# A change to a kernel

A Trainium2 kernel in raw Bass. Each change is traced through the code before it is run; then its result is given, and at the end why.

## The inputs

From the reference program:

~~~python
D_MODEL = 1024
BATCH = 1
SEQ = 512
DEPTH = 1
GRID_W = 64
CTX_LEN = 256
D_FF = 2816
MACARON_WEIGHT = 0.5
S5_WIDTH = 512
S5_GROUP = 16
S5_GROUPS = S5_WIDTH // S5_GROUP
S5_STATE = 64
GLA_HEADS = 4
GLA_DK = 64
GLA_DV = 128
GLA_KEY = GLA_HEADS * GLA_DK
GLA_VAL = GLA_HEADS * GLA_DV
GLA_GATE_RANK = 16
GLA_GATE_NORM = 16.0
GLA_CHUNK = 64
N_DIR = 2
N_BRANCH = 2
N_MOD = 9
RMS_EPS = 1e-6
D_IN = S5_WIDTH + 2 * GLA_KEY + 2 * GLA_VAL + N_DIR * GLA_GATE_RANK + N_BRANCH * D_MODEL
kernel_name = 'hybrid_s5_gla_macaron_dit_layer'
f32 = jnp.float32
~~~

The reference program's inputs, by name, type and shape:

~~~text
x: float32 [1, 512, 1024]
c: float32 [1, 1024]
ctx: float32 [1, 256, 1024]
c_ctx: float32 [1024]
ada_w: float32 [1, 1024, 9216]
ada_b: float32 [1, 9216]
ffn1_norm: float32 [1, 1024]
ffn1_w_gate: float32 [1, 1024, 2816]
ffn1_w_up: float32 [1, 1024, 2816]
ffn1_w_down: float32 [1, 2816, 1024]
mix_norm: float32 [1, 1024]
w_in: float32 [1, 1024, 4128]
s5_lambda_re: float32 [1, 2, 32, 64]
s5_lambda_im: float32 [1, 2, 32, 64]
s5_log_dt: float32 [1, 2, 32]
s5_b_re: float32 [1, 2, 32, 64, 16]
s5_b_im: float32 [1, 2, 32, 64, 16]
s5_c_re: float32 [1, 2, 32, 16, 64]
s5_c_im: float32 [1, 2, 32, 16, 64]
s5_d: float32 [1, 512]
s5_glu_w: float32 [1, 512, 512]
s5_glu_b: float32 [1, 512]
s5_out: float32 [1, 512, 1024]
gla_gate_up: float32 [1, 2, 16, 256]
gla_gate_b: float32 [1, 2, 256]
gla_norm: float32 [1, 512]
gla_out: float32 [1, 512, 1024]
w_o: float32 [1, 1024, 1024]
ffn2_norm: float32 [1, 1024]
ffn2_w_gate: float32 [1, 1024, 2816]
ffn2_w_up: float32 [1, 1024, 2816]
ffn2_w_down: float32 [1, 2816, 1024]
final_norm: float32 [1024]
~~~

## The kernel

This version passes the check below. Parts that the changes do not touch are left out, as marked.

~~~python
from contextlib import ExitStack
import math
import numpy as np
import concourse.bass as bass
from concourse import mybir
F32 = mybir.dt.float32
F32R = mybir.dt.float32r
I32 = mybir.dt.int32
ALU = mybir.AluOpType
ACT = mybir.ActivationFunctionType
AX = mybir.AxisListType
P = 128
D = 1024
KD = D // P
FF = 2816
NL, NC = 512, 256
NT = NL + NC
# ... lines 18 to 22 left out
CH = 8
# ... lines 24 to 27 left out
RANK = 16
# ... lines 29 to 33 left out
SEG = 4
NSEG = FF // P // SEG
TAIL = FF // P - NSEG * SEG
# ... lines 37 to 43 stand in the diff
    for name, count in parts:
        table[name] = n
        n += count
# ... lines 47 to 58 stand in the diff
PI_3 = float(np.float32(TWO_PI - PI_1 - PI_2))
ROUND = 12582912.0
PI_MAX = 3.1415925
def build(nc, a, out):
# ... lines 63 to 69 left out
    def place(name, shape, dt, at=None):
        size = int(np.prod(shape[1:])) * 4
        off = top[0] if at is None else at
        t = nc.alloc_sbuf_tensor_at(name, shape, dt, offset=off)
        if at is None:
            top[0] += (size + 63) // 64 * 64
        assert off + size <= nc.sbuf_usable_end, (name, off + size)
        return t
    KB = 1024
    w_raw = place("w_raw", [P, SLOTS, 1024], F32)
    w_hi = place("w_hi", [P, SLOTS, 1024], F32R)
    w_lo = place("w_lo", [P, SLOTS, 1024], F32R)
    h_at = top[0]
    h_hi = place("h_hi", [P, KD, NT], F32R)
    h_lo = place("h_lo", [P, KD, NT], F32R)
# ... lines 85 to 87 left out
    ones = place("ones", [P, P], F32)
    vecs = place("vecs", [P, P], F32)
    vt = place("vt", [P, P], F32)
    mod = place("mod", [P, NADA, 2], F32)
    amul = place("amul", [P, 3, KD, 2], F32)
    cs = place("cs", [P, KD, 2], F32)
    eps = place("eps", [P, 1], F32)
# ... lines 95 to 104 left out
    act_hi = place("act_hi", [P, SEG, NT], F32R)
    act_lo = place("act_lo", [P, SEG, NT], F32R)
    silu = place("silu", [P, 2, NT], F32)
# ... lines 108 to 114 stand in the diff
        size = int(np.prod(shape[1:])) * 4
        t = place(name, shape, dt, at=m[0])
# ... lines 117 to 126 left out
    glr = mix("glr", [2 * RANK, NT])
# ... lines 128 to 186 left out
    def lat(j):
        return ps[:, 2 * (j % 4), :]
    def ctx_(j):
# ... lines 190 to 205 stand in the diff
        def sem(name):
            return es.enter_context(nc.semaphore(name))
        job_done = sem("job_done")
# ... lines 209 to 218 stand in the diff
        silu_c = sem("silu_c")
        cols_ok = sem("cols_ok")
        act_hi_ok = sem("act_hi_ok")
        act_lo_ok = sem("act_lo_ok")
        sq_ok = sem("sq_ok")
        ssq_ok = sem("ssq_ok")
        rms_ok = sem("rms_ok")
        rstd_ok = sem("rstd_ok")
        xn_ok = sem("xn_ok")
        h_hi_ok = sem("h_hi_ok")
        h_ok = sem("h_ok")
# ... lines 230 to 276 left out
        def wait_read(eng, j):
            if j >= 4:
                eng.wait_ge(slot_read[j % 4], j // 4)
        def was_read(eng, j):
            eng.wait_ge(slot_read[j % 4], j // 4 + 1)
        def is_done(eng, j):
            eng.wait_ge(job_done, j + 1)
        SHIFT, SCALE_, GATE = 0, 1, 2
        @block.sync
        def _(sp):
            def unit(n, src, view):
                s = n % 4 if isinstance(n, int) else None
                sp.wait_ge(w_split, n + 1)
# ... lines 290 to 307 stand in the diff
                wd_src = wd.rearrange("(k p) c -> p k c", p=P)
                def seg(i, tiles):
                    n = first + i * (2 * SEG + 4)
                    for v in range(2 * tiles):
                        s = (first + v) % 4
                        sp.wait_ge(w_split, n + v + 1)
# ... lines 314 to 324 stand in the diff
                        sp.dma_start(raw(s, tiles, 256), wd_src[:, bass.ds(i * SEG, tiles), 256 * v:256 * v + 256])\
                            .then_inc(w_here[s], 16)
                with sp.Fori(0, NSEG) as i:
                    seg(i, SEG)
                seg(NSEG, TAIL)
# ... lines 330 to 337 left out
            sp.wait_ge(xn_ok, 2 * KD)
            sp.dma_start(x_scr, x[:, :, 0:NL]).then_inc(x_spilled, 16)
# ... lines 340 to 369 left out
            for q in range(8):
                n = UNIT["merge"] + q
                c0 = 256 * (q // 2)
# ... lines 373 to 383 left out
            for q in range(8):
                n = UNIT["wo"] + q
                if q == 1:
                    is_done(sp, JOB["merge"] + 15)
                    sp.dma_start(x[:, :, 0:NL], x_scr).then_inc(x_back, 16)
                unit(n, w_o[:, :, P * q:P * q + P], raw(n % 4, KD, P))
            ffn(UNIT["ffn2"], "ffn2", False)
            for t in range(4):
                sp.wait_ge(outc_ok, t + 1)
                sp.dma_start(out[0, P * t:P * t + P, :], out_sb[:, t % 2, :]).then_inc(out_done[t % 2], 16)
            for s in range(2):
                sp.wait_ge(out_done[s], 32)
        @block.gpsimd
        def _(pool):
            pool.sem_inc(w_split, 4)
            pool.memset(ident[:, :], 0.0).then_inc(pool_own, 1)
            pool.memset(ones[:, :], 1.0).then_inc(consts, 1)
            pool.memset(eps[:, :], EPS).then_inc(consts, 1)
            pool.memset(halfpi[:, :], math.pi / 2).then_inc(consts, 1)
# ... lines 403 to 437 stand in the diff
                    pool.memset(tri[:, :, :], 1.0).then_inc(pool_own, 1)
# ... lines 439 to 442 left out
                                       pattern=[[1, P]], channel_multiplier=-1).then_inc(masks_ok, 1)
# ... lines 444 to 457 stand in the diff
                                             stop=(i == len(terms) - 1 and q == 2))
                return last
            def wv(s, k, c):
                return [w[:, s, 0:k * c].rearrange("p (k c) -> p k c", k=k) for w in (w_hi, w_lo)]
# ... lines 462 to 465 left out
            transpose(lat(JOB["vec"])[:, 0:P], vecs[:, :]).then_inc(job_done, 1)
# ... lines 467 to 470 left out
            transpose(lat(j)[:, DG:2 * DG], lam_in[:, 1, :]).then_inc(job_done, 1)
# ... lines 472 to 485 left out
            for b in range(8):
# ... lines 487 to 492 left out
                last.then_inc(job_done, 1)
# ... lines 494 to 497 left out
                for g in range(8):
                    o = (lat if g < 4 else ctx_)(j)[0:GC, P * (g % 4):P * (g % 4) + P]
                    last = pe.matmul(o, bb[:, 8 * b + g, :],
# ... lines 501 to 519 stand in the diff
                norm_count[0] += 1
                wait_read(pe, j)
                for q in range(nb):
                    c = slice(512 * q, min(512 * q + 512, n))
                    last = pe.matmul((lat, ctx_)[q](j)[:, 0:c.stop - c.start], ones[:, :], ssq[:, c],
# ... lines 525 to 542 stand in the diff
                            if two:
                                mv = [(h_hi[:, k, 384 * q:384 * q + 384], h_lo[:, k, 384 * q:384 * q + 384],
                                       (lat, ctx_)[q](j)[:, 0:384]) for q in range(2)]
# ... lines 546 to 566 stand in the diff
                        if v == 0:
                            pe.wait_ge(act_lo_ok, act_base + tiles + i * SEG)
                        wh, wl = wv(s, tiles, 256)
                        for q in range(2):
                            j = js.down(2 * v + q)
                            slot_free(j)
                            terms = []
                            for k in range(tiles):
                                mv = [(act_hi[:, k, 0:NL], act_lo[:, k, 0:NL], lat(j))]
                                if two:
# ... lines 577 to 597 stand in the diff
                    if t == 0:
                        pe.wait_ge(w_split, n + 8)
                    wait_read(pe, j)
                    terms = []
                    for k in range(KD):
                        s = (n + k // 2) % 4
# ... lines 604 to 612 stand in the diff
                    pe.wait_ge(w_split, n + t + 5)
                    wait_read(pe, j)
                    wh, wl = wv((n + t) % 4, KD, c)
                    terms = []
                    for k in range(KD):
                        mv = [(h_hi[:, k, 0:NL], h_lo[:, k, 0:NL], lat(j)[0:c, :])]
                        if toks == NT:
# ... lines 620 to 626 stand in the diff
            tall_jobs(UNIT["q"], JOB["q"], 2, NL)
            for b in range(8):
# ... lines 629 to 636 left out
                last.then_inc(job_done, 1)
# ... lines 638 to 668 left out
            for b in range(8):
# ... lines 670 to 672 left out
                for q in range(4):
                    g = 4 * b + q
                    o = lat(j)[0:LCH, P * q:P * q + P]
                    c0 = NC // CH
# ... lines 677 to 683 left out
            for c in range(4):
# ... lines 685 to 691 left out
                last.then_inc(job_done, 1)
            pe.wait_ge(yl_ok, 4)
            for q in range(2):
                n = UNIT["glu"] + q
                pe.wait_ge(w_split, n + 5)
                wh, wl = wv(n % 4, 4, 256)
                for h in range(2):
                    j = JOB["glu"] + 2 * q + h
# ... lines 700 to 706 stand in the diff
                for d in range(2):
# ... lines 708 to 712 left out
                    last.then_inc(job_done, 1)
# ... lines 714 to 719 left out
                    last.then_inc(job_done, 1)
# ... lines 721 to 762 left out
            for c in range(4):
# ... lines 764 to 767 left out
                last.then_inc(job_done, 1)
            pe.wait_ge(yb_ok, 4)
            pe.wait_ge(yal_ok, 4)
            for q in range(8):
                n = UNIT["merge"] + q
                pe.wait_ge(w_split, n + 5)
                wh, wl = wv(n % 4, 4, 256)
                yh, yl = ((ya_hi, ya_lo), (yb_hi, yb_lo))[q % 2]
                for h in range(2):
                    j = JOB["merge"] + 2 * q + h
# ... lines 778 to 784 stand in the diff
                pe.wait_ge(w_split, n + 5)
                wait_read(pe, j)
# ... lines 787 to 796 stand in the diff
                j = JOB["out"] + t
                wait_read(pe, j)
                for k in range(KD):
                    last = transpose((lat if k < 4 else ctx_)(j)[:, P * (k % 4):P * (k % 4) + P],
                                     x[:, k, P * t:P * t + P])
                last.then_inc(job_done, 1)
        @block.scalar
        def _(act):
            own = [0]
            def link(ins):
                own[0] += 1
                ins.then_inc(act_own, 1)
                act.wait_ge(act_own, own[0])
# ... lines 810 to 837 left out
            for v, row in enumerate((104, 112)):
                ins = act.activation(cs[:, :, v], vt[:, row:row + 8], ACT.Silu)
# ... lines 840 to 843 left out
            for h in range(2):
                j = JOB["ct"] + h
                is_done(act, j)
                act.activation(cm[:, 32 * h:32 * h + 32, :].rearrange("p g c -> p (g c)"), lat(j), ACT.Copy,
                               scale=1.0).then_inc(s5_act, 1)
# ... lines 849 to 858 left out
            for b in range(8):
# ... lines 860 to 863 left out
                act.activation(bt_sb[:, 0, :, :].rearrange("p (h g) c -> p h (g c)", h=2), both(j, 512), ACT.Copy)\
                    .then_inc(slot_read[j % 4], 1)
# ... lines 866 to 875 left out
            def norm(q, j, n):
                for k in range(KD):
# ... lines 878 to 895 stand in the diff
                    act.wait_ge(xn_ok, KD * q + k + 1)
# ... lines 897 to 923 stand in the diff
            for s in range(CH):
                j = JOB["u"] + s
                is_done(act, j)
                act.activation(u_tok[:, :, s, :], lat(j)[0:NCH, :].rearrange("p (g c) -> p g c", c=GC), ACT.Copy)\
                    .then_inc(slot_read[j % 4], 1)
            act.wait_ge(gla_c, 1)
            for d in range(2):
                act.dma_start(gate_up[RANK * d:RANK * d + RANK, d, :], a["gla_gate_up"][0, d]).then_inc(small_in, 16)
# ... lines 932 to 935 left out
            def evac_tokens(j, dst, n, rows, scale=1.0):
                is_done(act, j)
                ins = act.activation(w_major(dst[:, 0:NL]), row_major(lat(j)[0:rows, :]), ACT.Copy, scale=scale)
                if n == NT:
                    ins = act.activation(dst[:, NL:NT], ctx_(j)[0:rows, 0:NC], ACT.Copy)
# ... lines 941 to 1007 left out
            for ti in range(2):
                for d in range(2):
# ... lines 1010 to 1012 left out
                    dst = g_a[:, :].rearrange("p (b c) -> p b c", b=2)
# ... lines 1014 to 1038 left out
                for t in range(4):
                    is_done(act, j)
                    act.activation(o_sb[:, t, 2 * DV * ti:2 * DV * ti + 2 * DV], lat(j)[:, 0:2 * DV], ACT.Copy)\
                        .then_inc(slot_read[j % 4], 1)
                    was_read(act, j)
                    act.sem_inc(o_ok, 1)
                    j += 1
            act.wait_ge(o_rs, 1)
            act.activation(oms[:, :], oms[:, :], ACT.Sqrt, bias=eps[:, :], scale=1.0 / DV).then_inc(o_rs, 1)
            for c in range(4):
                j = JOB["ybt"] + c
                was_read(act, j)
                act.activation(yb_hi[:, c, :], r_sb[:, c, :], ACT.Copy).then_inc(ybh_ok, 1)
            for t in range(KD):
# ... lines 1053 to 1059 stand in the diff
                is_done(act, j)
                if t >= 2:
                    act.wait_ge(out_done[t % 2], 16)
                act.activation(out_sb[:, t % 2, :].rearrange("p (b c) -> p b c", b=2), both(j, 512), ACT.Copy)\
                    .then_inc(slot_read[j % 4], 1)
                was_read(act, j)
                act.sem_inc(outc_ok, 1)
        @block.vector
        def _(dve):
            own = [0]
            def link(ins):
                own[0] += 1
                ins.then_inc(dve_own, 1)
                dve.wait_ge(dve_own, own[0])
            TT, TS, STT = dve.tensor_tensor, dve.tensor_scalar, dve.scalar_tensor_tensor
# ... lines 1075 to 1142 left out
                dve.sem_inc(slot_read[(JOB["ct"] + h) % 4], 1)
            for b in range(8):
# ... lines 1145 to 1171 left out
                for half in range(2):
                    gh = slice(g0 + 4 * half, g0 + 4 * half + 4)
                    src = (lat, ctx_)[half](j)[0:GC, :].rearrange("p (g t c) -> p g t c", g=4, c=GC)
                    if fwd:
                        ins = dve.tensor_copy(kf[:, gh, 7:15, :], src)
                    else:
                        dve.tensor_copy(kf[:, gh, 0:7, :], src[:, :, 0:7, :])
                        ins = TT(kf[:, gh, 7, :], src[:, :, 7, :], kf[:, gh, 7, :], ALU.add)
                ins.then_inc(slot_read[j % 4], 1)
                was_read(dve, j)
            tmp = ptmp[0:GC, :, :, :].rearrange("p a b c -> p (a b c)")[:, 0:G * GC].rearrange("p (g c) -> p g c", g=G)
# ... lines 1183 to 1207 stand in the diff
                    for k in range(KD):
                        STT(x[:, k, 0:n], x[:, k, 0:n], vt[:, 96 + k:97 + k], rstd[:, 0:n], ALU.mult, ALU.mult)\
                            .then_inc(fin_ok, 1)
                    return
# ... lines 1212 to 1250 stand in the diff
                            dst, sl = (t[:, f_ % 2, :].rearrange("p (b c) -> p b c", b=2) for t in (gu, silu))
# ... lines 1252 to 1267 stand in the diff
                        g = 24 * q + 16 + k
                        ins = STT(x[:, k, 0:NL], lat(j), mod[:, g, 0:1], x[:, k, 0:NL], ALU.mult, ALU.add)
                        if n == NT:
# ... lines 1271 to 1280 stand in the diff
            scale_cols(2, 88)
            norm(1, JOB["norm1"], NT)
            for q in range(4):
                was_read(dve, JOB["xs"] + 12 + q)
            def step(jj, count, first=False):
# ... lines 1286 to 1289 left out
                if not first:
                    dve.wait_ge(scan_step, count)
# ... lines 1292 to 1299 left out
            with dve.Fori(0, 31) as i:
                for q in range(3):
                    jj = i * 3 + (2 + q)
                    count = i * 15 + (5 + 5 * q)
# ... lines 1304 to 1415 left out
            for t in range(KD):
# ... lines 1417 to 1422 left out
                TT(mt[:, t % 2, 0, :], lat(ja), gates[:, t % 2, 0, :], ALU.mult).then_inc(slot_read[ja % 4], 1)
                is_done(dve, jb)
                TT(mt[:, t % 2, 1, :], lat(jb), gates[:, t % 2, 1, :], ALU.mult).then_inc(slot_read[jb % 4], 1)
                was_read(dve, ja)
                was_read(dve, jb)
                TT(mt[:, t % 2, 2, :], mt[:, t % 2, 0, :], mt[:, t % 2, 1, :], ALU.add).then_inc(m32_ok, 1)
                dve.wait_ge(m32_ok, t + 1)
                dve.wait_ge(mh_ok, t + 1)
                TT(m_lo[:, t, :], mt[:, t % 2, 2, :], m_hi[:, t, :].bitcast(F32), ALU.subtract).then_inc(m_ok, 1)
            dve.wait_ge(x_back, 16)
            for k in range(KD):
                j = JOB["wo"] + k
# ... lines 1435 to 1440 stand in the diff
_INS = ['x', 'c', 'ctx', 'c_ctx', 'ada_w', 'ada_b', 'ffn1_norm', 'ffn1_w_gate', 'ffn1_w_up', 'ffn1_w_down', 'mix_norm',
        'w_in', 's5_lambda_re', 's5_lambda_im', 's5_log_dt', 's5_b_re', 's5_b_im', 's5_c_re', 's5_c_im', 's5_d',
# ... lines 1443 to 1459 left out
~~~

## The check

Each version is built for the chip and then run in the instruction-level simulator with its race detector on. The run must end, and the outputs must be finite and agree with the reference within bounds. A version can fail by a data race, a semaphore race, a deadlock, NaN or inf, wrong values, a read of memory that it has not written, or a refusal by the build. The simulator fills memory that was never written with NaN and refuses most reads of bytes that still belong to an earlier tile.

## Change 1, to the kernel above

~~~diff
--- before.py
+++ after.py
@@ -37,7 +37,10 @@
 SLOTS = 4
 FFN_UNITS = NSEG * (2 * SEG + 4) + 2 * TAIL + 4
 FFN_JOBS = NSEG * (2 * SEG + KD) + 2 * TAIL + KD
-ADA_JOBS = 2 * (SEG * NSEG + TAIL)
+ADA_START = 3
+ADA_RING = 4
+JSEG = 2 * SEG + KD
+USEG = 2 * SEG + 4
 UNIT, JOB = {}, {}
 def _number(table, parts):
     n = 0
@@ -47,12 +50,25 @@
     table["end"] = n
 _number(UNIT, [("ffn1", FFN_UNITS), ("u", 4), ("glr", 1), ("k", 2), ("q", 2), ("v", 4), ("r", 4), ("ga", 8),
                ("gb", 8), ("glu", 2), ("merge", 8), ("wo", 8), ("ffn2", FFN_UNITS)])
-_number(JOB, [("vec", 1), ("lam", 1), ("ct", 2), ("x", KD), ("prep", 16), ("ada", 1), ("norm0", 1), ("ffn1", FFN_JOBS + ADA_JOBS),
+_number(JOB, [("vec", 1), ("lam", 1), ("ct", 2), ("x", KD), ("prep", 16), ("ada", ADA_START), ("norm0", 1), ("ffn1", FFN_JOBS),
               ("norm1", 1), ("u", CH), ("glr", 1), ("k", 2), ("q", 2), ("ut", 8), ("xs", 16), ("v", 4), ("vt", 6), ("r", 4),
               ("ga", 8), ("gb", 8), ("y", 8), ("yt", 4), ("glu", 4), ("gla", 32), ("ybt", 4), ("merge", 16),
               ("wo", KD), ("norm2", 1), ("ffn2", FFN_JOBS), ("norm3", 1), ("out", 4)])
 NADA = 9 * KD
-ADA0 = 2 * KD
+def last_user(n):
+    for name in ("glr", "k", "q", "v", "r", "ga", "gb", "wo"):
+        if UNIT[name] <= n < UNIT[name] + {"glr": 1, "k": 2, "q": 2, "v": 4, "r": 4}.get(name, 8):
+            return JOB[name] + n - UNIT[name]
+    for name in ("glu", "merge"):
+        if UNIT[name] <= n < UNIT[name] + {"glu": 2, "merge": 8}[name]:
+            return JOB[name] + 2 * (n - UNIT[name]) + 1
+    if UNIT["u"] <= n < UNIT["u"] + 4:
+        return JOB["u"] + CH - 1
+    for name in ("ffn1", "ffn2"):
+        v = n - UNIT[name] - NSEG * USEG
+        if 0 <= v < 2 * TAIL + 4:
+            return JOB[name] + NSEG * JSEG + (v if v < 2 * TAIL else 2 * TAIL + 2 * (v - 2 * TAIL) + 1)
+    raise ValueError(n)
 TWO_PI = 2 * math.pi
 PI_1 = 6.28125
 PI_2 = float(np.float32(np.round((TWO_PI - PI_1) * 2**20) / 2**20))
@@ -108,7 +124,8 @@
     gu = place("gu", [P, 2, NT], F32)
     ssq = place("ssq", [P, NT], F32)
     rstd = place("rstd", [P, NT], F32)
-    ada_w = place("ada_w", [P, 2, 1024], F32)
+    ada_w = place("ada_w", [P, ADA_RING, D], F32)
+    ada_acc = place("ada_acc", [P, 2, D], F32)
     ffn_end = top[0]
     m = [scratch_at]
     def mix(name, shape, dt=F32):
@@ -190,16 +207,14 @@
         return ps[:, 2 * (j % 4) + 1, :]
     def both(j, n):
         return ps[:, 2 * (j % 4):2 * (j % 4) + 2, 0:n]
-    def ada_cols(j, n):
-        return lat(j)[:, 0:2 * n].rearrange("p (t v) -> p t v", v=2)
+    def ada_cols(j, c0=0):
+        return lat(j)[:, c0:c0 + 2 * KD].rearrange("p (t v) -> p t v", v=2)
+    ADA_COL = 384
     class Seg:
-        def __init__(self, jobs, tiles, ada):
-            self.jobs, self.step = jobs, 2 if ada else 1
-            self.down0 = 2 * tiles * self.step
+        def __init__(self, jobs, tiles):
+            self.jobs, self.down0 = jobs, 2 * tiles
         def gu(self, v):
-            return self.jobs + v * self.step
-        def ada(self, v):
-            return self.jobs + v * self.step + 1
+            return self.jobs + v
         def down(self, k):
             return self.jobs + self.down0 + k
     with ExitStack() as es:
@@ -209,10 +224,9 @@
         slot_read = [sem(f"slot_read{s}") for s in range(4)]
         w_here = [sem(f"w_here{s}") for s in range(4)]
         w_split = sem("w_split")
-        w_used = sem("w_used")
         hi_made = sem("hi_made")
-        ada_here = [sem(f"ada_here{s}") for s in range(2)]
-        ada_used = sem("ada_used")
+        ada_here = [sem(f"ada_here{s}") for s in range(ADA_RING)]
+        acc_ok = sem("acc_ok")
         consts = sem("consts")
         small_in = sem("small_in")
         x_landed = sem("x_landed")
@@ -290,18 +304,20 @@
                 sp.dma_start(view, src).then_inc(w_here[s], 16)
             def raw(s, k, c):
                 return w_raw[:, s, 0:k * c].rearrange("p (k c) -> p k c", k=k)
-            def ada_tile(t, s):
-                sp.wait_ge(ada_used, t + 1)
-                sp.dma_start(ada_w[:, s, :].rearrange("p (k c) -> p k c", k=KD),
-                             a["ada_w"][0].rearrange("(k p) c -> p k c", p=P)[:, :, bass.ds(t * P, P)])\
+            def ada_tile(g, k):
+                s = k % ADA_RING
+                if not isinstance(g, int) or KD * g + k >= ADA_RING:
+                    sp.wait_ge(acc_ok, g * 16 + (2 * (k - ADA_RING) + 2))
+                sp.dma_start(ada_w[:, s, :], a["ada_w"][0][P * k:P * k + P, bass.ds(g * D, D)])\
                     .then_inc(ada_here[s], 16)
             for t in range(4):
                 sp.dma_start(x_in[:, t, :], a["x"][0, P * t:P * t + P, :]).then_inc(x_landed, 16)
             for t in range(2):
                 sp.dma_start(x_in[:, 4 + t, :], a["ctx"][0, P * t:P * t + P, :]).then_inc(x_landed, 16)
+            for g in range(ADA_START):
+                for k in range(KD):
+                    ada_tile(g, k)
             sp.wait_ge(k_out, 16)
-            for t in range(ADA0):
-                ada_tile(t, t % 2)
             def ffn(first, pre, with_ada):
                 wg, wu, wd = (a[f"{pre}_{w}"][0] for w in ("w_gate", "w_up", "w_down"))
                 gu_src = [w.rearrange("(k p) c -> p k c", p=P) for w in (wg, wu)]
@@ -314,11 +330,8 @@
                         sp.dma_start(raw(s, KD, P), gu_src[v % 2][:, :, bass.ds(i * (SEG * P) + (v // 2) * P, P)])\
                             .then_inc(w_here[s], 16)
                         if with_ada:
-                            if tiles == SEG:
-                                ada_tile(i * 8 + (ADA0 + v), v % 2)
-                            else:
-                                for q in range(4):
-                                    ada_tile(ADA0 + 8 * NSEG + 4 * v + q, q % 2)
+                            for k in range(KD * v // (2 * tiles), KD * (v + 1) // (2 * tiles)):
+                                ada_tile(i + ADA_START, k)
                     for v in range(4):
                         s = (first + v) % 4
                         sp.wait_ge(w_split, n + 2 * tiles + v + 1)
@@ -403,35 +416,35 @@
             pool.wait_ge(pool_own, 1)
             pool.affine_select(out=ident[:, :], in_=ident[:, :], compare_op=ALU.not_equal, fill=1.0, base=0,
                                pattern=[[-1, P]], channel_multiplier=1).then_inc(consts, 1)
-            def split(n, s, cols):
-                pool.wait_ge(w_here[s], 16 * ((s_use(n)) + 1))
-                pool.wait_ge(w_used, n + 1)
+            def parts(s, cols, made):
                 pool.tensor_scalar(w_hi[:, s, 0:cols], w_raw[:, s, 0:cols], 1.0, 1.0, ALU.mult, ALU.mult)\
                     .then_inc(hi_made, 1)
-                pool.wait_ge(hi_made, n + 1)
+                pool.wait_ge(hi_made, made)
                 pool.tensor_tensor(w_lo[:, s, 0:cols], w_raw[:, s, 0:cols], w_hi[:, s, 0:cols].bitcast(F32),
                                    ALU.subtract).then_inc(w_split, 1)
-            def s_use(n):
-                return n // 4
-            def ffn(first):
-                with pool.Fori(0, (FFN_UNITS - 4) // 4) as i:
-                    for v in range(4):
-                        s = (first + v) % 4
-                        pool.wait_ge(w_here[s], i * 16 + 16 * ((first + v) // 4 + 1))
-                        pool.wait_ge(w_used, i * 4 + (first + v + 1))
+            def split(n, cols):
+                pool.wait_ge(w_here[n % 4], 16 * (n // 4 + 1))
+                is_done(pool, last_user(n - 4))
+                parts(n % 4, cols, n + 1)
+            def ffn(units, jobs):
+                with pool.Fori(0, NSEG) as i:
+                    for v in range(USEG):
+                        n = units + v
+                        user = jobs + (v - 4 if v >= 4 and v - 4 < 2 * SEG else 2 * SEG + 2 * v + 1 - JSEG)
+                        pool.wait_ge(w_here[n % 4], i * (4 * USEG) + 16 * (n // 4 + 1))
+                        pool.wait_ge(job_done, i * JSEG + (user + 1))
                         pool.sem_inc(slot_taken, 1)
-                        pool.tensor_scalar(w_hi[:, s, :], w_raw[:, s, :], 1.0, 1.0, ALU.mult, ALU.mult)\
-                            .then_inc(hi_made, 1)
-                        pool.wait_ge(hi_made, i * 4 + (first + v + 1))
-                        pool.tensor_tensor(w_lo[:, s, :], w_raw[:, s, :], w_hi[:, s, :].bitcast(F32),
-                                           ALU.subtract).then_inc(w_split, 1)
-                for v in range(FFN_UNITS - 4, FFN_UNITS):
-                    split(first + v, (first + v) % 4, TAIL * 256)
+                        parts(n % 4, 1024, i * USEG + (n + 1))
+                for v in range(2 * TAIL + 4):
+                    n = units + NSEG * USEG + v
+                    pool.wait_ge(w_here[n % 4], 16 * (n // 4 + 1))
+                    is_done(pool, jobs + NSEG * JSEG + (v - 4 if v >= 4 else 2 * v + 1 - KD))
+                    parts(n % 4, 1024 if v < 2 * TAIL else TAIL * 256, n + 1)
             pool.wait_ge(k_out, 16)
-            ffn(UNIT["ffn1"])
+            ffn(UNIT["ffn1"], JOB["ffn1"])
             n = UNIT["u"]
             while n < UNIT["ffn2"]:
-                split(n, n % 4, 8 * 2 * RANK if n == UNIT["glr"] else 1024)
+                split(n, 8 * 2 * RANK if n == UNIT["glr"] else 1024)
                 if n == UNIT["u"] + 3:
                     pool.wait_ge(h_ok, 2 * KD)
                     pool.memset(zmask[:, :], 1.0).then_inc(pool_own, 1)
@@ -444,14 +457,15 @@
                     pool.affine_select(out=tri[:, 1, :], in_=tri[:, 1, :], compare_op=ALU.is_ge, fill=0.0, base=0,
                                        pattern=[[-1, P]], channel_multiplier=1).then_inc(masks_ok, 1)
                 n += 1
-            ffn(UNIT["ffn2"])
+            is_done(pool, JOB["wo"] + 5)
+            ffn(UNIT["ffn2"], JOB["ffn2"])
         @block.tensor
         def _(pe):
-            pe.sem_inc(w_used, 4)
-            pe.sem_inc(ada_used, 2)
-            def split_mm(terms, check=True):
+            def split_mm(terms, k_wait=None):
                 last = None
                 for i, (sh, sl, moving) in enumerate(terms):
+                    if k_wait is not None:
+                        pe.wait_ge(h_ok, k_wait + i + 1)
                     for q, (st, part) in enumerate(((sl, 0), (sh, 1), (sh, 0))):
                         for mv in moving:
                             last = pe.matmul(mv[2], st, mv[part], start=(i == 0 and q == 0),
@@ -501,19 +515,17 @@
                                      cp[:, b % 2, g, lag0:lag0 + 8, :].rearrange("p s c -> p (s c)"),
                                      start=True, stop=True)
                 last.then_inc(job_done, 1)
-            def ada_tile(o, s, here):
-                pe.wait_ge(ada_here[s], here)
-                for k in range(KD):
-                    last = pe.matmul(o, ada_w[:, s, P * k:P * k + P], cs[:, k, :],
-                                     start=(k == 0), stop=(k == KD - 1))
-                last.then_inc(ada_used, 1)
-            pe.wait_ge(silu_c, 1)
-            j = JOB["ada"]
-            wait_read(pe, j)
-            for t in range(ADA0):
-                ada_tile(ada_cols(j, ADA0)[:, t, :], t % 2, 16 * (t // 2 + 1))
-            pe.wait_ge(ada_used, 2 + ADA0)
-            pe.sem_inc(job_done, 1)
+            def ada_sums(cols):
+                for t in range(KD):
+                    for v in range(2):
+                        last = pe.matmul(cols[:, t, v:v + 1], ada_acc[:, v, P * t:P * t + P], ones[:, 0:1],
+                                         start=True, stop=True)
+                return last
+            for g in range(ADA_START):
+                j = JOB["ada"] + g
+                pe.wait_ge(acc_ok, 16 * (g + 1))
+                wait_read(pe, j)
+                ada_sums(ada_cols(j)).then_inc(job_done, 1)
             def norm_sum(j, n):
                 nb = 1 if n == NL else 2
                 pe.wait_ge(ssq_ok, norm_count[0] * KD + KD)
@@ -525,18 +537,20 @@
                                      start=True, stop=True)
                 last.then_inc(job_done, 1)
             norm_count = [0]
-            def ffn(units, jobs, n, h_value, with_ada, act_base):
+            def ffn(units, jobs, n, norms, act_base):
                 two = n == NT
                 def seg(i, tiles):
-                    un = units + i * (2 * SEG + 4)
-                    js = Seg(jobs, tiles, with_ada)
-                    jseg = (2 * SEG * js.step + KD)
+                    un = units + i * USEG
+                    js = Seg(jobs, tiles)
                     def slot_free(j):
-                        pe.wait_ge(slot_read[j % 4], j // 4 + i * (jseg // 4))
+                        pe.wait_ge(slot_read[j % 4], j // 4 + i * (JSEG // 4))
                     for v in range(2 * tiles):
                         s, j = (units + v) % 4, js.gu(v)
                         pe.wait_ge(w_split, un + (v + 5))
                         slot_free(j)
+                        if two and v == 2 * tiles - 1:
+                            pe.wait_ge(acc_ok, i * 16 + 16 * (ADA_START + 1))
+                            ada_sums(ada_cols(j, ADA_COL))
                         wh, wl = wv(s, KD, P)
                         terms = []
                         for k in range(KD):
@@ -546,21 +560,7 @@
                             else:
                                 mv = [(h_hi[:, k, 0:NL], h_lo[:, k, 0:NL], lat(j))]
                             terms.append((wh[:, k, :], wl[:, k, :], mv))
-                        split_mm(terms).then_inc(job_done, 1)
-                        pe.wait_ge(job_done, (j + 1) + i * jseg)
-                        pe.sem_inc(w_used, 1)
-                        if with_ada:
-                            j = js.ada(v)
-                            slot_free(j)
-                            if tiles == SEG:
-                                ada_tile(ada_cols(j, 1)[:, 0, :], v % 2, i * 64 + 16 * ((ADA0 + v) // 2 + 1))
-                            else:
-                                for q in range(4):
-                                    t = ADA0 + 8 * NSEG + 4 * v + q
-                                    ada_tile(ada_cols(j, 4)[:, q, :], q % 2, 16 * (t // 2 + 1))
-                            done = (2 + ADA0 + v + 1 + i * 8) if tiles == SEG else 2 + ADA0 + 8 * NSEG + 4 * v + 4
-                            pe.wait_ge(ada_used, done)
-                            pe.sem_inc(job_done, 1)
+                        split_mm(terms, KD * norms if v == 0 else None).then_inc(job_done, 1)
                     for v in range(4):
                         s = (units + 2 * tiles + v) % 4
                         pe.wait_ge(w_split, un + (2 * tiles + v + 5))
@@ -577,21 +577,14 @@
                                     mv.append((act_hi[:, k, NL:NT], act_lo[:, k, NL:NT], ctx_(j)[:, 0:NC]))
                                 terms.append((wh[:, k, P * q:P * q + P], wl[:, k, P * q:P * q + P], mv))
                             split_mm(terms).then_inc(job_done, 1)
-                        pe.wait_ge(job_done, (j + 1) + i * jseg)
-                        pe.sem_inc(w_used, 1)
                 with pe.Fori(0, NSEG) as i:
                     seg(i, SEG)
                 seg(NSEG, TAIL)
             norm_sum(JOB["norm0"], NT)
-            pe.wait_ge(h_ok, KD)
-            ffn(UNIT["ffn1"], JOB["ffn1"], NT, None, True, 0)
+            ffn(UNIT["ffn1"], JOB["ffn1"], NT, 0, 0)
             norm_sum(JOB["norm1"], NT)
-            pe.wait_ge(h_ok, 2 * KD)
             def hview(t, k, cols):
                 return t[:, k, :][:, cols]
-            def used(n, j):
-                is_done(pe, j)
-                pe.sem_inc(w_used, 1)
             def wide_jobs(n, j0, count, cols, rows):
                 for t in range(count):
                     j = j0 + t
@@ -604,9 +597,7 @@
                         mv = [(w_hi[:, s, 512 * (k % 2):512 * (k % 2) + 512], w_lo[:, s, 512 * (k % 2):512 * (k % 2) + 512],
                                lat(j)[0:rows, :])]
                         terms.append((cols(h_hi, k, t), cols(h_lo, k, t), mv))
-                    split_mm(terms).then_inc(job_done, 1)
-                is_done(pe, j0 + count - 1)
-                pe.sem_inc(w_used, 4)
+                    split_mm(terms, KD if t == 0 else None).then_inc(job_done, 1)
             def tall_jobs(n, j0, count, toks, c=P):
                 for t in range(count):
                     j = j0 + t
@@ -620,7 +611,6 @@
                             mv.append((h_hi[:, k, NL:NT], h_lo[:, k, NL:NT], ctx_(j)[0:c, 0:NC]))
                         terms.append((wh[:, k, :], wl[:, k, :], mv))
                     split_mm(terms).then_inc(job_done, 1)
-                    used(n + t, j)
             wide_jobs(UNIT["u"], JOB["u"], CH, lambda h, k, t: h[:, k, t:NT:CH], NCH)
             tall_jobs(UNIT["glr"], JOB["glr"], 1, NT, 2 * RANK)
             tall_jobs(UNIT["k"], JOB["k"], 2, NT)
@@ -700,7 +690,6 @@
                     wait_read(pe, j)
                     split_mm([(wh[:, k, P * h:P * h + P], wl[:, k, P * h:P * h + P],
                                [(y_hi[:, k, :], y_lo[:, k, :], lat(j))]) for k in range(4)]).then_inc(job_done, 1)
-                used(n, j)
             pe.wait_ge(small_in, 16 * 22)
             j = JOB["gla"]
             for ti in range(2):
@@ -778,7 +767,6 @@
                     wait_read(pe, j)
                     split_mm([(wh[:, k, P * h:P * h + P], wl[:, k, P * h:P * h + P],
                                [(yh[:, k, :], yl[:, k, :], lat(j))]) for k in range(4)]).then_inc(job_done, 1)
-                used(n, j)
             pe.wait_ge(m_ok, KD)
             for q in range(KD):
                 n, j = UNIT["wo"] + q, JOB["wo"] + q
@@ -787,10 +775,8 @@
                 wh, wl = wv(n % 4, KD, P)
                 split_mm([(wh[:, k, :], wl[:, k, :], [(m_hi[:, k, :], m_lo[:, k, :], lat(j))])
                           for k in range(KD)]).then_inc(job_done, 1)
-                used(n, j)
             norm_sum(JOB["norm2"], NL)
-            pe.wait_ge(h_ok, 3 * KD)
-            ffn(UNIT["ffn2"], JOB["ffn2"], NL, None, False, FF // P)
+            ffn(UNIT["ffn2"], JOB["ffn2"], NL, 2, FF // P)
             norm_sum(JOB["norm3"], NL)
             pe.wait_ge(fin_ok, KD)
             for t in range(4):
@@ -878,18 +864,15 @@
                     if q == 0:
                         was_read(act, JOB["x"] + k)
                     else:
-                        was_read(act, (JOB["ffn1"] + FFN_JOBS + ADA_JOBS - KD, JOB["wo"], JOB["ffn2"] + FFN_JOBS - KD)[q - 1] + k)
+                        was_read(act, (JOB["ffn1"] + FFN_JOBS - KD, JOB["wo"], JOB["ffn2"] + FFN_JOBS - KD)[q - 1] + k)
                     if k >= 2 or q:
                         act.wait_ge(ssq_ok, KD * q + k - 1)
                     act.activation(silu[:, k % 2, 0:n], x[:, k, 0:n], ACT.Square).then_inc(sq_ok, 1)
                 is_done(act, j)
+                ins = act.activation(rstd[:, 0:NL], lat(j), ACT.Sqrt, bias=eps[:, :], scale=1.0 / D)
                 if n == NT:
-                    act.activation(rstd[:, 0:NL], lat(j), ACT.Sqrt, bias=eps[:, :], scale=1.0 / D)
-                    act.activation(rstd[:, NL:NT], ctx_(j)[:, 0:NC], ACT.Sqrt, bias=eps[:, :], scale=1.0 / D)\
-                        .then_inc(slot_read[j % 4], 1)
-                else:
-                    act.activation(rstd[:, 0:NL], lat(j), ACT.Sqrt, bias=eps[:, :], scale=1.0 / D)\
-                        .then_inc(slot_read[j % 4], 1)
+                    ins = act.activation(rstd[:, NL:NT], ctx_(j)[:, 0:NC], ACT.Sqrt, bias=eps[:, :], scale=1.0 / D)
+                ins.then_inc(slot_read[j % 4], 1)
                 if q == 3:
                     return
                 for k in range(KD):
@@ -897,27 +880,26 @@
                     parts = [(slice(0, NL), 0)] + ([(slice(NL, NT), 1)] if n == NT else [])
                     for c, v in parts:
                         ins = act.activation(h_hi[:, k, c], gu[:, k % 2, c], ACT.Identity,
-                                             bias=mod[:, 24 * q + k, v:v + 1], scale=amul[:, q, k, v:v + 1])
+                                             bias=mod[:, 24 * q + k, v:v + 1])
                     ins.then_inc(h_hi_ok, 1)
-            def ffn(jobs, n, ada):
+            def ffn(jobs, n):
                 def seg(i, tiles):
-                    js = Seg(jobs, tiles, ada)
-                    jseg = 2 * SEG * js.step + KD
+                    js = Seg(jobs, tiles)
                     for f in range(tiles):
                         jg, ju = js.gu(2 * f), js.gu(2 * f + 1)
                         dst, src = silu[:, f % 2, 0:n], lat(jg)
                         if n == NT:
                             dst, src = dst.rearrange("p (b c) -> p b c", b=2), both(jg, 384)
-                        act.wait_ge(job_done, (jg + 1) + i * jseg)
+                        act.wait_ge(job_done, (jg + 1) + i * JSEG)
                         act.activation(dst, src, ACT.Silu).then_inc(slot_read[jg % 4], 1)
-                        act.wait_ge(slot_read[ju % 4], (ju // 4 + 1) + i * (jseg // 4))
+                        act.wait_ge(slot_read[ju % 4], (ju // 4 + 1) + i * (JSEG // 4))
                         act.activation(act_hi[:, f, 0:n], gu[:, f % 2, 0:n], ACT.Copy).then_inc(act_hi_ok, 1)
                 with act.Fori(0, NSEG) as i:
                     seg(i, SEG)
                 seg(NSEG, TAIL)
             act.wait_ge(cols_ok, 1)
             norm(0, JOB["norm0"], NT)
-            ffn(JOB["ffn1"], NT, True)
+            ffn(JOB["ffn1"], NT)
             act.wait_ge(cols_ok, 2)
             norm(1, JOB["norm1"], NT)
             act.wait_ge(h_ok, 2 * KD)
@@ -1053,7 +1035,7 @@
                 act.wait_ge(m32_ok, t + 1)
                 act.activation(m_hi[:, t, :], mt[:, t % 2, 2, :], ACT.Copy).then_inc(mh_ok, 1)
             norm(2, JOB["norm2"], NL)
-            ffn(JOB["ffn2"], NL, False)
+            ffn(JOB["ffn2"], NL)
             norm(3, JOB["norm3"], NL)
             for t in range(4):
                 j = JOB["out"] + t
@@ -1183,25 +1165,43 @@
             link(TT(tmp, dg5[:, :].unsqueeze(2).to_broadcast([GC, G, GC]),
                     ident[0:GC, 0:GC].unsqueeze(1).to_broadcast([GC, G, GC]), ALU.mult))
             TT(kf[:, :, 7, :], kf[:, :, 7, :], tmp, ALU.add).then_inc(k_ok, 1)
-            def ada_batch(j, dst, nt, b_cols):
-                TT(dst, ada_cols(j, nt), b_cols.unsqueeze(2).to_broadcast([P, nt, 2]), ALU.add)\
-                    .then_inc(slot_read[j % 4], 1)
+            def ada_add(g, k):
+                s = k % ADA_RING
+                dve.wait_ge(ada_here[s], g * (16 * KD // ADA_RING) + 16 * (k // ADA_RING + 1))
+                for v in range(2):
+                    if k == 0:
+                        TS(ada_acc[:, v, :], ada_w[:, s, :], cs[:, k, v:v + 1], None, ALU.mult).then_inc(acc_ok, 1)
+                    else:
+                        dve.wait_ge(acc_ok, g * 16 + (2 * k + v - 1))
+                        STT(ada_acc[:, v, :], ada_w[:, s, :], cs[:, k, v:v + 1], ada_acc[:, v, :],
+                            ALU.mult, ALU.add).then_inc(acc_ok, 1)
+            def ada_bias(cols, t):
+                return TT(mod[:, t, :], cols, vt[:, t].unsqueeze(2).to_broadcast([P, KD, 2]), ALU.add)
             def scale_cols(q, g_row):
                 STT(amul[:, q, :, :], mod[:, 24 * q + 8:24 * q + 16, :], 1.0,
                     vt[:, g_row:g_row + 8].unsqueeze(2).to_broadcast([P, 8, 2]), ALU.add, ALU.mult).then_inc(cols_ok, 1)
             dve.wait_ge(silu_c, 1)
-            is_done(dve, JOB["ada"])
-            ada_batch(JOB["ada"], mod[:, 0:ADA0, :], ADA0, vt[:, 0:ADA0])
-            was_read(dve, JOB["ada"])
+            for g in range(ADA_START):
+                if g:
+                    is_done(dve, JOB["ada"] + g - 1)
+                for k in range(KD):
+                    ada_add(g, k)
+                if g:
+                    ada_bias(ada_cols(JOB["ada"] + g - 1), slice(KD * (g - 1), KD * g))\
+                        .then_inc(slot_read[(JOB["ada"] + g - 1) % 4], 1)
+            j = JOB["ada"] + ADA_START - 1
+            is_done(dve, j)
+            ada_bias(ada_cols(j), slice(KD * (ADA_START - 1), KD * ADA_START)).then_inc(slot_read[j % 4], 1)
+            was_read(dve, j)
             scale_cols(0, 72)
+            def add_square(q, k, n):
+                dve.wait_ge(sq_ok, KD * q + k + 1)
+                if k == 0:
+                    dve.tensor_copy(ssq[:, 0:n], silu[:, 0, 0:n]).then_inc(ssq_ok, 1)
+                else:
+                    dve.wait_ge(ssq_ok, KD * q + k)
+                    TT(ssq[:, 0:n], ssq[:, 0:n], silu[:, k % 2, 0:n], ALU.add).then_inc(ssq_ok, 1)
             def norm(q, j, n):
-                for k in range(KD):
-                    dve.wait_ge(sq_ok, KD * q + k + 1)
-                    if k == 0:
-                        dve.tensor_copy(ssq[:, 0:n], silu[:, 0, 0:n]).then_inc(ssq_ok, 1)
-                    else:
-                        dve.wait_ge(ssq_ok, KD * q + k)
-                        TT(ssq[:, 0:n], ssq[:, 0:n], silu[:, k % 2, 0:n], ALU.add).then_inc(ssq_ok, 1)
                 was_read(dve, j)
                 link(dve.reciprocal(rstd[:, 0:n], rstd[:, 0:n]))
                 if q == 3:
@@ -1212,39 +1212,33 @@
                 parts = [(slice(0, NL), 0)] + ([(slice(NL, NT), 1)] if n == NT else [])
                 def xn(k):
                     if k >= 2:
-                        dve.wait_ge(h_hi_ok, KD * q + k - 1)
-                    TT(gu[:, k % 2, 0:n], x[:, k, 0:n], rstd[:, 0:n], ALU.mult).then_inc(xn_ok, 1)
+                        dve.wait_ge(h_ok, KD * q + k - 1)
+                    for c, v in parts:
+                        ins = STT(gu[:, k % 2, c], x[:, k, c], amul[:, q, k, v:v + 1], rstd[:, c], ALU.mult, ALU.mult)
+                    ins.then_inc(xn_ok, 1)
+                xn(0)
                 for k in range(KD):
-                    xn(k)
+                    if k + 1 < KD:
+                        xn(k + 1)
                     dve.wait_ge(xn_ok, KD * q + k + 1)
+                    dve.wait_ge(h_hi_ok, KD * q + k + 1)
                     for c, v in parts:
-                        ins = TS(silu[:, k % 2, c], gu[:, k % 2, c], amul[:, q, k, v:v + 1],
-                                 mod[:, 24 * q + k, v:v + 1], ALU.mult, ALU.add)
-                    link(ins)
-                    dve.wait_ge(h_hi_ok, KD * q + k + 1)
-                    TT(h_lo[:, k, 0:n], silu[:, k % 2, 0:n], h_hi[:, k, 0:n].bitcast(F32), ALU.subtract)\
-                        .then_inc(h_ok, 1)
+                        ins = STT(h_lo[:, k, c], gu[:, k % 2, c], mod[:, 24 * q + k, v:v + 1],
+                                  h_hi[:, k, c].bitcast(F32), ALU.add, ALU.subtract)
+                    ins.then_inc(h_ok, 1)
             def ffn(jobs, n, q, act_base):
                 def seg(i, tiles):
-                    js = Seg(jobs, tiles, q == 0)
-                    jseg = 2 * SEG * js.step + KD
+                    js = Seg(jobs, tiles)
                     def done(j):
-                        dve.wait_ge(job_done, (j + 1) + i * jseg)
+                        dve.wait_ge(job_done, (j + 1) + i * JSEG)
                     def read(j):
-                        dve.wait_ge(slot_read[j % 4], (j // 4 + 1) + i * (jseg // 4))
-                    def modulation(v):
-                        j = js.ada(v)
-                        done(j)
-                        if tiles == SEG:
-                            t = bass.ds(i * 8 + (ADA0 + v), 1)
-                            ada_batch(j, mod[:, t, :], 1, vt[:, t])
-                        else:
-                            t = ADA0 + 8 * NSEG + 4 * v
-                            ada_batch(j, mod[:, t:t + 4, :], 4, vt[:, t:t + 4])
+                        dve.wait_ge(slot_read[j % 4], (j // 4 + 1) + i * (JSEG // 4))
+                    ada = ((0, 3), (3, 6), (6, 8), (8, 8)) if tiles == SEG else ((0, 5), (5, 8))
                     for f_ in range(tiles):
                         jg, ju = js.gu(2 * f_), js.gu(2 * f_ + 1)
                         if q == 0:
-                            modulation(2 * f_)
+                            for k in range(*ada[f_]):
+                                ada_add(i + ADA_START, k)
                         read(jg)
                         done(ju)
                         if n == NT:
@@ -1252,16 +1246,13 @@
                             src = both(ju, 384)
                         else:
                             dst, src, sl = gu[:, f_ % 2, 0:n], lat(ju), silu[:, f_ % 2, 0:n]
+                        if q == 0 and f_ == tiles - 1:
+                            ada_bias(ada_cols(ju, ADA_COL), bass.ds(i * KD + KD * ADA_START, KD))
                         STT(dst, src, 0.5, sl, ALU.mult, ALU.mult).then_inc(slot_read[ju % 4], 1)
                         read(ju)
                         dve.wait_ge(act_hi_ok, (act_base + f_ + 1) + i * SEG)
                         TT(act_lo[:, f_, 0:n], gu[:, f_ % 2, 0:n], act_hi[:, f_, 0:n].bitcast(F32), ALU.subtract)\
                             .then_inc(act_lo_ok, 1)
-                        if q == 0:
-                            modulation(2 * f_ + 1)
-                    if q == 0:
-                        for v in range(2 * tiles - 2, 2 * tiles):
-                            read(js.ada(v))
                     for k in range(KD):
                         j = js.down(k)
                         done(j)
@@ -1271,10 +1262,16 @@
                             ins = STT(x[:, k, NL:NT], ctx_(j)[:, 0:NC], mod[:, g, 1:2], x[:, k, NL:NT],
                                       ALU.mult, ALU.add)
                         ins.then_inc(slot_read[j % 4], 1)
+                        if tiles == TAIL and k:
+                            add_square(q + 1, k - 1, n)
+                    if tiles == TAIL:
+                        add_square(q + 1, KD - 1, n)
                     read(js.down(KD - 1))
                 with dve.Fori(0, NSEG) as i:
                     seg(i, SEG)
                 seg(NSEG, TAIL)
+            for k in range(KD):
+                add_square(0, k, NT)
             norm(0, JOB["norm0"], NT)
             ffn(JOB["ffn1"], NT, 0, 0)
             scale_cols(1, 80)
@@ -1435,6 +1432,9 @@
                 is_done(dve, j)
                 STT(x[:, k, 0:NL], lat(j), mod[:, 40 + k, 0:1], x[:, k, 0:NL], ALU.mult, ALU.add)\
                     .then_inc(slot_read[j % 4], 1)
+                if k:
+                    add_square(2, k - 1, NL)
+            add_square(2, KD - 1, NL)
             norm(2, JOB["norm2"], NL)
             ffn(JOB["ffn2"], NL, 2, FF // P)
             norm(3, JOB["norm3"], NL)
~~~

### Trace

1. The hunks, in order.
- Constants: ADA_START=3, ADA_RING=4, JSEG=16, USEG=12; the job table gets "ada" with 3 jobs and "ffn1" without ada jobs; `last_user` is new.
- SBUF: `ada_w` becomes [P,4,1024], and `ada_acc` [P,2,1024] is new.
- `ada_cols` gets an offset, and `Seg` loses its ada jobs.
- Semaphores: `w_used` and `ada_used` go, `acc_ok` is new, `ada_here` has four.
- SP: `ada_tile(g, k)` loads 128 rows by 1024 columns; 24 of them come ahead of the `k_out` wait.
- Pool: splits wait on `job_done` instead of `w_used`.
- PE: `ada_sums` with `ones`; `h_ok` is waited per k; `used` goes.
- ACT: norm without scale, job numbers, one `slot_read` increment.
- DVE: `ada_add`, `ada_bias`, `add_square` moved out of `norm` into the tail of `ffn` and into the wo loop; `xn` and `h_lo` use STT.

2. Numbers. FF/P=22, NSEG=5, TAIL=2, FFN_UNITS=68, FFN_JOBS=92. Jobs: ada 28 to 30, norm0 31, ffn1 32 to 123, norm1 124, wo 260, norm2 268, ffn2 269. Units: u 68, glr 72, k 73, q 75, v 77, r 81, ga 85, gb 93, glu 101, merge 103, wo 111, ffn2 119. Ada groups are 3 at the start, 5 in the loop and 1 in the tail: 9, which covers NADA=72 tiles.

3. Pool's new slot waits. In the loop, v=4..11 waits for gu job v-4, and v=0..3 waits for `jobs + 2v - 7`, the second job of the previous down unit. At i=1, v=0 this gives jobs+9, down job 1, which is right. At i=0 of ffn1 it gives jobs 25, 27, 29, 31; PE reaches norm0 (31) without weights, so nothing cycles. For ffn2 it gives 262, 264, 266, 268, against true users 264 to 267. `is_done(pool, JOB["wo"] + 5)` covers v=0 and v=1; 266 and 268 cover the rest. Tail: v<4 gives jobs+73+2v, v>=4 gives jobs+80+v-4, both right. `last_user(64)` is ffn1+85, the second job of the first tail down unit; `last_user(101)` is glu+1. `w_here` at i adds 48, three uses of each slot. These close.

4. The ada ring. `ada_tile` waits `acc_ok >= 16g + 2(k-4) + 2`, that is, both STTs of the tile four earlier in the ring. `ada_here[s]` reaches 32g+16(k//4+1), which DVE waits for. In `ada_add`, value v at k waits 16g+2k+v-1, exactly the increment of (k-1, v). Before a new group, DVE has `is_done` of the previous sums, or `done(ju)` of the previous segment, so `ada_acc` is not overwritten under PE.

5. Does the ring deadlock inside a segment? At v=4 SP waits for acc k=0, done at f=0; at v=7 it waits for k=3, done at f=1. DVE at f=1 needs tiles 3 to 5, at f=2 tiles 6 and 7. PE waits for the group only at v=7, and f=2 needs only jobs 4 and 5 besides. In the tail, DVE f=0 needs tiles 0 to 4, loaded by SP v=2 after acc k=0; f=1 needs 5 to 7. No cycle there.

6. PSUM. `ada_sums(ada_cols(j, ADA_COL))` writes columns 384 to 399 of the bank whose columns 0 to 383 the same job fills. The following `start` clears written bits over the bank; the Trainium skill's PSUM page says it clears bits, not data, and no later matmul of the job names those columns. DVE reads after `done(ju)` and increments `slot_read` afterwards. The sum is right: `ada_acc` as stationary against `ones[:, 0:1]` adds over partitions, and column g*1024+128t lands in mod index 8g+t.

7. Early `ada_w` loads. The first four tiles no longer follow `k_out`. Whether earlier scratch lies over `ada_w` is decided by left-out lines; this stays open. The SBUF growth is 16 KiB; the total cannot be formed.

8. `norm` rewritten. ACT computes gu+mod into `h_hi`, and DVE computes gu+mod-h_hi into `h_lo`. `xn(k)` waits `h_ok` for k-2, whose DVE step had waited for `h_hi_ok`. Both readers of `gu` are therefore finished. PE waits `KD * norms + i + 1` on the first job and sees every k. Values and order close.

9. `add_square` inside the tail. DVE's `ffn` with q=0 runs `seg(NSEG, TAIL)`, where `if tiles == TAIL and k: add_square(q + 1, k - 1, n)`. At k=1 that is `add_square(1, 0, 768)`, which runs `dve.wait_ge(sq_ok, KD * q + k + 1)` with q=1, k=0: `sq_ok >= 9`. After norm 0, `sq_ok` is 8.

10. Who makes the ninth increment? Only ACT's `norm(1, ...)`, through `ACT.Square).then_inc(sq_ok, 1)`. Would ACT be there? Its stream is `ffn(JOB["ffn1"], NT)`, then `act.wait_ge(cols_ok, 2)`, then `norm(1, JOB["norm1"], NT)`. The wait for `cols_ok` stands before the first Square.

11. Who makes `cols_ok` reach 2? The printed increment is in `scale_cols`. DVE calls `scale_cols(0, 72)` before the first norm, giving 1, and `scale_cols(1, 80)` only after `ffn(JOB["ffn1"], NT, 0, 0)` has returned. `ffn` cannot return: it sits at `sq_ok >= 9` in the tail at k=1. So ACT waits for DVE's `scale_cols(1, 80)` and DVE waits for ACT's Square. In the old code the sums were in `norm`, after `scale_cols(1, 80)`, so no cycle existed.

12. Can anything break the cycle? The wait of 9 cannot be met by norm 0's eight squares. No other `cols_ok` increment is printed; each queue is in order, so neither engine passes its wait. PE then runs out as well: tail down jobs beyond the four PSUM slots need DVE's `slot_read`.

13. The sister places. Norm 2: DVE's wo loop calls `add_square(2, k - 1, NL)`, and ACT goes into `norm(2, ...)` after its `m_hi` work, with no `cols_ok` wait printed. Norm 3 follows `ffn(JOB["ffn2"], NL)` directly. Norm 0 runs `add_square(0, k, NT)` after `scale_cols(0, 72)`. Only norm 1 is affected.

14. Weighing. The early `ada_w` loads are a possible race that unseen placement decides. The cycle between `cols_ok` and `sq_ok` at the end of the first FFN holds on every schedule and for all data. The forecast is a hang, with DVE at `sq_ok >= 9` and ACT at `cols_ok >= 2`.

Verdict before the run: it deadlocks (chance of passing: 3 in 100).

### Result

The version deadlocked.

~~~text
DeadlockException: Deadlock detected!
simulate(): machine quiescent with 43 timeline(s) still parked — deadlock:
  core 0 I-2650: parked on SemWait { wait: SyncWait { sync_type: semaphore, id: 103, ant_name: Some("slot_read2"), wait_mode: sem_ge_imm, wait_value: Some(30), wait_reg: None }, receive_overhead_ns: 29 }
  core 0 I-2668: parked on Devi
~~~

## Trying a fix

Steps 9 to 11 found this fault. The cut message shows `slot_read2` awaited at 30: PE's `slot_free` for job 122 needs job 118 read, while DVE sits behind job 117 at `sq_ok >= 9`, and ACT sits at `cols_ok >= 2`. ACT's wait must go: its norm no longer reads `amul`, and `xn_ok` orders `mod`.

~~~diff
--- before.py
+++ after.py
@@ -901,5 +901,4 @@
             norm(0, JOB["norm0"], NT)
             ffn(JOB["ffn1"], NT)
-            act.wait_ge(cols_ok, 2)
             norm(1, JOB["norm1"], NT)
             act.wait_ge(h_ok, 2 * KD)
~~~

ACT now squares block k as soon as down job 116+k is read, so `sq_ok` reaches 9 and DVE goes on. The bias columns of `mod` stay ordered, because each is read after an `xn_ok` increment that DVE makes after `scale_cols(1, 80)`. What remains is placement: `ssq` is now written during the wo jobs, when scratch of the mix may still be read, and `ada_w` is loaded early. Left-out lines decide both, so a pass is more likely than not, but not sure. Chance of passing: 66 in 100.

The patched version passed the check.

The pass confirms that the cycle is gone and that the check finds no fault in the early `ada_w` loads or in `ssq` written during the wo jobs; the patched version was not run on a chip. It cures, adds no order and gives up no part of the change. The printed lines show no other norm with this cycle. "must go" is too strong: moving the wait behind the Squares also breaks the cycle. "as soon as down job 116+k is read" is false from k=2, where `ssq_ok` must also reach `KD * q + k - 1`.

## Why change 1 failed

The rule comes from the code: an engine's stream is in order, so a wait ahead of the increment that its own release depends on can never be met. Before the change the sums stood in DVE's `norm`, after `scale_cols(1, 80)`, and that call let ACT through to its Squares. A chip would hang too; the Trainium skill's page on debugging hangs lists an unsatisfiable set of semaphore waits as a usual cause (not run there).

The trace in hindsight. The forecast was right, and steps 9 to 11 decided it; they hold. One small false step: step 4 says "both STTs of the tile four earlier"; for k=4 that tile is k=0, whose two increments come from `TS`, though the count 16g + 2 is right. Step 7 rested on left-out lines: the early `ada_w` loads stand unchanged in the patched version, so its pass settles the unformed space total, and it settles that placement doubt for the check, but not for a chip. The counts of steps 2 and 3, among them jobs 260 and 269 and the Pool waits 262 to 268, recount correctly.

To carry over. When a reduction is moved from one phase into the loop before it, list for each wait it carries which engine makes the increment, and check that this engine is not held, ahead of that increment, by a wait whose release comes, directly or through other engines, only after the moved wait.
